# A change to a kernel

A Trainium2 kernel in Tile. Each change is traced through the code before it is run; then its result is given, and at the end why.

## The inputs

From the reference program:

~~~python
D_MODEL = 1024
BATCH = 1
SEQ = 512
DEPTH = 1
N_META = 16
POOL_WIDTH = D_MODEL
POOL_GROUPS = 4
POOL_GROUP_DIM = POOL_WIDTH // POOL_GROUPS
POOL_WINDOWS = (2, 4, 8, 16)
SSM_EXPAND = 2
D_INNER = SSM_EXPAND * D_MODEL
SSM_HEAD_DIM = 64
SSM_HEADS = D_INNER // SSM_HEAD_DIM
SSM_GROUPS = 8
HEADS_PER_GROUP = SSM_HEADS // SSM_GROUPS
D_STATE = 128
CONV_WIDTH = 4
CHUNK = 128
D_XBC = D_INNER + 2 * SSM_GROUPS * D_STATE
D_FF = 4 * D_MODEL
N_BRANCHES = 2
EPS = 1e-5
OFF_POOL = 0
OFF_Z = OFF_POOL + POOL_WIDTH
OFF_XBC = OFF_Z + D_INNER
OFF_DT = OFF_XBC + D_XBC
OFF_GATE = OFF_DT + SSM_HEADS
IN_COLS = OFF_GATE + N_BRANCHES * D_MODEL
kernel_name = "hybrid_pool_ssd_gated_parallel"
_drawn_inputs = setup_inputs
def setup_inputs(seed: int = 0) -> dict:
    key = jax.random.key(seed)
    ks = jax.random.split(key, 24)
    f32 = jnp.float32
    nrm = lambda k, shape, s: jax.random.normal(k, shape, f32) * s
    dt_init = jnp.exp(jax.random.uniform(ks[9], (DEPTH, SSM_HEADS), f32, np.log(1e-3), np.log(1e-1)))
    return {
        "x": nrm(ks[0], (BATCH, SEQ, D_MODEL), 1.0),
        "meta_tokens": nrm(ks[1], (N_META, D_MODEL), 1.0),
        "mix_norm_w": 1.0 + nrm(ks[2], (DEPTH, D_MODEL), 0.02),
        "w_in": nrm(ks[3], (DEPTH, D_MODEL, IN_COLS), D_MODEL ** -0.5),
        "b_gate": nrm(ks[4], (DEPTH, N_BRANCHES * D_MODEL), 0.02),
        "pool_w_group": nrm(ks[5], (DEPTH, POOL_GROUPS, POOL_GROUP_DIM, POOL_GROUP_DIM), POOL_GROUP_DIM ** -0.5),
        "pool_scale": 1.0 + nrm(ks[6], (DEPTH, POOL_WIDTH), 0.02),
        "w_pool_up": nrm(ks[7], (DEPTH, POOL_WIDTH, D_MODEL), POOL_WIDTH ** -0.5),
        "conv_w": nrm(ks[8], (DEPTH, CONV_WIDTH, D_XBC), CONV_WIDTH ** -0.5),
        "conv_b": nrm(ks[10], (DEPTH, D_XBC), 0.02),
        "dt_bias": dt_init + jnp.log(-jnp.expm1(-dt_init)),
        "a_log": jnp.log(jax.random.uniform(ks[11], (DEPTH, SSM_HEADS), f32, 1.0, 16.0)),
        "d_skip": 1.0 + nrm(ks[12], (DEPTH, SSM_HEADS), 0.02),
        "ssd_norm_w": 1.0 + nrm(ks[13], (DEPTH, D_INNER), 0.02),
        "w_ssd_out": nrm(ks[14], (DEPTH, D_INNER, D_MODEL), D_INNER ** -0.5),
        "w_o": nrm(ks[15], (DEPTH, D_MODEL, D_MODEL), D_MODEL ** -0.5),
        "mlp_norm_w": 1.0 + nrm(ks[16], (DEPTH, D_MODEL), 0.02),
        "w_ff1": nrm(ks[17], (DEPTH, D_MODEL, D_FF), D_MODEL ** -0.5),
        "w_ff2": nrm(ks[18], (DEPTH, D_FF, D_MODEL), 0.5 * D_FF ** -0.5),
        "final_norm_w": 1.0 + nrm(ks[19], (D_MODEL,), 0.02),
    }
def setup_inputs(seed=0):
    import zlib
    import numpy as np
    out = dict(_drawn_inputs(seed))
    spreads = {}
    factors = {'mix_norm_w': 3.344,
     'b_gate': 8.0,
     'pool_scale': 6.852,
     'conv_b': 24.968,
     'd_skip': 64.0,
     'ssd_norm_w': 48.392,
     'mlp_norm_w': 16.776,
     'final_norm_w': 8.091}
    for name, (base, spread) in spreads.items():
        noise = np.random.default_rng([zlib.crc32(name.encode()), seed]).standard_normal(out[name].shape)
        drawn = base * np.exp(spread * noise) if base else spread * noise
        out[name] = __import__('jax').numpy.asarray(drawn.astype(out[name].dtype))
    for name, factor in factors.items():
        out[name] = (out[name] * factor).astype(out[name].dtype)
    return out
~~~

## The kernel

This version passes the check below. Parts that the changes do not touch are left out, as marked.

~~~python
from contextlib import ExitStack, nullcontext
import numpy as np
import concourse.bass as bass
from concourse import mybir
from concourse._compat import with_exitstack
from concourse.masks import make_identity
F32 = mybir.dt.float32
F32R = mybir.dt.float32r
AF = mybir.ActivationFunctionType
ALU = mybir.AluOpType
P = 128
D = 1024
SEQ = 512
NM = 16
L = SEQ + NM
HALF = L // 2
NK = D // P
G = 8
R = 4
HEADS = 32
DI = 2048
FF = 4096
EPS = 1e-5
WIN = (2, 4, 8, 16)
OFF_Z = 1024
OFF_XBC = 3072
OFF_DT = 7168
OFF_GATE = 7200
V_MIX, V_BG, V_PS, V_CW, V_CB, V_DS, V_SN, V_MN, V_DTB, V_AL = (
    0, 8, 24, 32, 160, 192, 208, 224, 232, 233)
V_N = 234
GATES_FIRST = 4
GATE_AT = {1: 4, 2: 5, 3: 6}
POOL_ORDER = (3, 2, 1, 0)
MERGE = (0, 4, 1, 5, 2, 6, 3, 7)
WO_ORDER = [(q, i) for q in ("b11", "b12", "b22") for i in range(2)]
WARM = 9
SKIP = 8
TN = (L - SKIP) // 2
SUMS_AT = (1, 2, 3, 5)
@with_exitstack
def kernel_body(ctx: ExitStack, tc, xT, x, w, vec, fnw, out):
    nc = tc.nc
    act, dve, pe, pool = nc.scalar, nc.vector, nc.tensor, nc.gpsimd
    const = ctx.enter_context(tc.tile_pool(name="const", bufs=1, side="left"))
    wp = ctx.enter_context(tc.tile_pool(name="wp", bufs=4, side="left"))
    dram = ctx.enter_context(tc.tile_pool(name="dram", bufs=1, space=bass.MemoryType.DRAM))
    psa = ctx.enter_context(tc.tile_pool(name="psa", bufs=2, space=bass.MemoryType.PSUM))
    psb = ctx.enter_context(tc.tile_pool(name="psb", bufs=4, space=bass.MemoryType.PSUM))
    nblk = [0]
    def block_tiles():
        b = nblk[0]
        nblk[0] += 1
        return (b, wp.tile([P, 1024], F32, tag="raw", name=f"raw{b}", bufs=3),
                wp.tile([P, 1024], F32R, tag="whi", name=f"whi{b}"),
                wp.tile([P, 1024], F32R, tag="wlo", name=f"wlo{b}"))
    def block_load(t, c):
        nc.sync.dma_start(t[1][:, c], w[t[0], :, c])
    def block_part(t, c):
        block_load(t, c)
        block_split(t, c)
    def block_split(t, c):
        b, raw, hi, lo = t
        act.copy(hi[:, c], raw[:, c])
        dve.tensor_tensor(lo[:, c], raw[:, c], hi[:, c].bitcast(F32), op=ALU.subtract)
    def block():
        t = block_tiles()
        block_part(t, slice(0, 1024))
        return t[2:]
    def raw_block():
        b = nblk[0]
        nblk[0] += 1
        t = wp.tile([P, 1024], F32, tag="raw", name=f"raw{b}", bufs=3)
        nc.sync.dma_start(t, w[b])
        return t
    def split_form(src, c, name):
        hi = wp.tile([P, 1024], F32R, tag="whi", name=f"whi{name}")
        lo = wp.tile([P, 1024], F32R, tag="wlo", name=f"wlo{name}")
        act.copy(hi[:, c], src[:, c])
        dve.tensor_tensor(lo[:, c], src[:, c], hi[:, c].bitcast(F32), op=ALU.subtract)
        return hi, lo
    def units():
        while True:
            hi, lo = block()
            for j in range(NK):
                yield hi[:, j * P : (j + 1) * P], lo[:, j * P : (j + 1) * P]
    def mm3s(ps, pairs, first=True, last=True):
        for n, ((ah, al), (bh, bl)) in enumerate(pairs):
            pe.matmul(ps, ah, bh, start=first and n == 0, stop=False)
            pe.matmul(ps, ah, bl, start=False, stop=False)
        for n, ((ah, al), (bh, bl)) in enumerate(pairs):
            pe.matmul(ps, al, bh, start=False, stop=last and n == len(pairs) - 1)
    ident = const.tile([P, P], F32, name="ident")
    make_identity(nc, ident)
    ones_r = const.tile([P, P], F32R, name="ones_r")
    ones_f = const.tile([P, P], F32, name="ones_f")
    dve.memset(ones_f, 1.0)
    dve.tensor_copy(ones_r, ones_f)
    tri = const.tile([P, P], F32, name="tri")
    pool.affine_select(out=tri, in_=ones_f, compare_op=ALU.is_ge, fill=0.0, base=0,
                       pattern=[[1, P]], channel_multiplier=-1)
    sel = const.tile([P, 2, P], F32, name="sel")
    dve.tensor_copy(sel[:, 0, :], ident[:, P - 1 : P].to_broadcast([P, P]))
    dve.tensor_copy(sel[:, 1, :], ident[:, NM - 1 : NM].to_broadcast([P, P]))
    eps = const.tile([P, 1], F32, name="eps")
    dve.memset(eps, EPS)
    vs = const.tile([P, V_N], F32, name="vs")
    nc.scalar.dma_start(vs, vec)
    def col(off, i, n=P):
        return vs[:n, off + i : off + i + 1]
    dtok = const.tile([P, 2, 4, HEADS], F32, name="dtok")
    dtm = const.tile([NM, 2, HEADS], F32, name="dtm")
    dec = const.tile([P, 4, HEADS], F32, name="dec")
    cdec = const.tile([P, 4, HEADS], F32, name="cdec")
    decm = const.tile([NM, HEADS], F32, name="decm")
    u_stack = ExitStack()
    up = u_stack.enter_context(tc.tile_pool(name="up", bufs=1, side="left"))
    uh = [up.tile([P, 64 + SEQ], F32R, name=f"uh{k}")[:, 64 - NM :] for k in range(NK)]
    ul = [up.tile([P, 64 + SEQ], F32R, name=f"ul{k}")[:, 64 - NM :] for k in range(NK)]
    gc_stack = ExitStack()
    gc = gc_stack.enter_context(tc.tile_pool(name="gc", bufs=2, side="left", reuse_waits="tile"))
    m1p = ctx.enter_context(tc.tile_pool(name="m1p", bufs=1, side="right", reuse_waits="tile"))
    m1 = [m1p.tile([P, SEQ], F32, tag=f"m1_{d}", name=f"m1_{d}") for d in range(NK)]
    def psum2(name):
        return psa.tile([P, 1024], F32, tag="mm", name=name)
    def psum1(name):
        return psb.tile([P, 512], F32, tag="s", name=name)
    def proj_step(outs, k, wblk, rhs):
        wh, wl = (t[:, k * P : (k + 1) * P] for t in wblk)
        for o, c in outs:
            pe.matmul(o, wh, rhs[0][k][:, c], start=k == 0, stop=False)
            pe.matmul(o, wh, rhs[1][k][:, c], start=False, stop=False)
        for o, c in outs:
            pe.matmul(o, wl, rhs[0][k][:, c], start=False, stop=k == NK - 1)
    def proj(outs, wblk, rhs):
        for part in range(2):
            for k in range(NK):
                wt = wblk[part][:, k * P : (k + 1) * P]
                for o, c in outs:
                    pe.matmul(o, wt, rhs[0][k][:, c], start=part == 0 and k == 0, stop=part == 1 and k == NK - 1)
                    if part == 0:
                        pe.matmul(o, wt, rhs[1][k][:, c], start=False, stop=False)
    def wide(ps, skip=0):
        h = (L - skip) // 2
        runs = [(ps[:, 512 - h : 512], slice(skip, skip + h)),
                (ps[:, 512 : 512 + h], slice(skip + h, L))]
        return runs, ps[:, 512 - h : 512 + h]
    def narrow(ps):
        return [(ps, slice(NM, L))]
    pre_stack = ExitStack()
    pre = pre_stack.enter_context(tc.tile_pool(name="pre", bufs=1, side="right"))
    xt = [pre.tile([P, L], F32, name=f"xt{k}") for k in range(NK)]
    xh = [pre.tile([P, 64 + SEQ], F32R, name=f"xh{k}")[:, 64 - NM :] for k in range(NK)]
    xl = [pre.tile([P, 64 + SEQ], F32R, name=f"xl{k}")[:, 64 - NM :] for k in range(NK)]
    pre.tile([P, 24], F32, name="x_pad")
    rsb = pre.tile([P, L], F32, name="rsb")
    q = pre.tile([P, L], F32, name="q")
    X, U = (xh, xl), (uh, ul)
    H = HEADS
    HF = (slice(0, HALF), slice(HALF, L))
# ... lines 161 to 165 left out
    wdt = pre.tile([P, NK, H], F32, name="wdt")
    wB, wC = block_tiles(), block_tiles()
    e32 = pre.tile([P, 2 * H], F32, name="e32")[:, :H]
# ... lines 169 to 174 left out
    def x_load(k):
        nc.sync.dma_start(xt[k], xT[:, k, :])
    def x_split(k):
        act.activation(xh[k], xt[k], AF.Copy, scale=col(V_MIX, k))
        dve.scalar_tensor_tensor(xl[k], xt[k], col(V_MIX, k), xh[k].bitcast(F32),
                                 op0=ALU.mult, op1=ALU.subtract)
    def dt_step(kb):
        for i, run in enumerate(HF):
            for c in range(4):
                k = kb + c
                pe.matmul(pdt[i][c * H : (c + 1) * H, :HALF], wdt[:, k, :], xt[k][:, run],
                          start=kb == 0, stop=kb == 4, skip_group_check=True)
    def bc_step(k):
        proj_step(runsB, k, wB[2:], X)
        proj_step(runsC, k, wC[2:], X)
# ... lines 190 to 200 left out
    def square(k):
        if k == 0:
            act.activation(q, xt[k], AF.Square)
        else:
            s = pre.tile([P, L], F32, tag="sq", name=f"sq{k}", bufs=2)
            act.activation(s, xt[k], AF.Square)
            dve.tensor_tensor(q, q, s, op=ALU.add)
# ... lines 208 to 221 left out
    dts_ = pre.tile([P, L], F32, name="dtp")
# ... lines 223 to 225 left out
    for o, n, at in ((0, P, lambda c: NM + c * P), (P, NM, lambda c: 0)):
# ... lines 227 to 230 left out
    def col_sums(name, qt, n2, tags, bufs=1):
        qh = n2.tile(list(qt.shape), F32R, tag=tags[0], name=f"qh{name}", bufs=bufs)
        ql = n2.tile(list(qt.shape), F32R, tag=tags[1], name=f"ql{name}", bufs=bufs)
        act.copy(qh, qt)
        dve.tensor_tensor(ql, qt, qh.bitcast(F32), op=ALU.subtract)
        return qh, ql
    NT = L // 6
# ... lines 238 to 240 left out
    rs = pre.tile([NT, 6], F32, name="rs")
    rsh = pre.tile([NT, 6], F32R, name="rsh")
    rsl = pre.tile([NT, 6], F32R, name="rsl")
# ... lines 244 to 248 left out
    for t, name in ((rsh, "dgh"), (rsl, "dgl")):
        d = pre.tile([NT, 6, NT], F32R, tag="sq", name=name, bufs=2)
# ... lines 251 to 261 left out
    dp = dts.enter_context(tc.tile_pool(name="dp", bufs=1, side="right"))
    W = P + NM
    def dtile(name):
        return dp.tile([P, W], F32, name=name)
# ... lines 266 to 272 left out
    ea = dp.tile([P, 1], F32, name="ea")
# ... lines 274 to 288 left out
    acs_d = dram.tile([H, SEQ], F32, name="acs_d")
# ... lines 290 to 307 left out
    u_d = [dram.tile([P, 2 * TN], F32, name=f"u_d{k}") for k in range(NK)]
    def norm_u():
        for k in range(NK):
            dve.scalar_tensor_tensor(xt[k], xt[k], col(V_MIX, k), rsb, op0=ALU.mult, op1=ALU.mult)
            nc.gpsimd.dma_start(u_d[k], xt[k][:, SKIP:])
            act.copy(uh[k], xt[k])
            dve.tensor_tensor(ul[k], xt[k], uh[k].bitcast(F32), op=ALU.subtract)
    def conv(dst, src, ct):
        n = dst.shape[-1]
        e = src.shape[-1] - n
        act.activation(dst, src[:, e:], AF.Identity, bias=col(V_CB, ct), scale=col(V_CW, ct * 4 + 3))
        for j in range(1, 4):
            o = max(0, j - e)
            dve.scalar_tensor_tensor(dst[:, o:], src[:, e + o - j : e + n - j],
                                     col(V_CW, ct * 4 + 3 - j), dst[:, o:], op0=ALU.mult, op1=ALU.add)
        act.activation(dst, dst, AF.Silu)
    def group_tiles(g):
        xc = gc.tile([P, 2, L], F32, tag="xc", name=f"xc{g}")
        bt = gc.tile([P, L], F32, tag="bt", name=f"bt{g}")
        ct = gc.tile([P, SEQ], F32, tag="ct", name=f"ct{g}")
        zt = gc.tile([P, 2, SEQ], F32, tag="zt", name=f"zt{g}", bufs=1)
        return xc, bt, ct, zt
    def first_raw(name, ps, skip):
        r = pre.tile([P, L - skip], F32, tag="raw0", name=f"raw0_{name}", bufs=4)
        act.copy(r, ps)
        dve.tensor_tensor(r, r, rsb[:, skip:], op=ALU.mult)
        return r
    def group_proj(g, cur, gate=None):
        first = g == 0
        xc, bt, ct, zt = cur
# ... lines 338 to 349 left out
        ps = psum2(f"pz{g}")
# ... lines 351 to 361 left out
        yield
    def bc(ap, n):
        return ap.unsqueeze(len(ap.shape)).to_broadcast(list(ap.shape) + [n])
    def ssd(g, cur):
        xc, bt, ct, zt = cur
        hs = slice(R * g, R * g + R)
# ... lines 368 to 370 left out
        abc = gs.tile([P, R, SEQ], F32, tag="abc", name=f"abc{g}")
        abc_load[g] = nc.gpsimd.dma_start(abc, acs_d[hs, :].partition_broadcast(P))
        xdt = gs.tile([P, 4, R, 64], F32, tag="xdt", name=f"xdt{g}")
        xdtm = gs.tile([NM, R, 64], F32, tag="xdtm", name=f"xdtm{g}")
        btok = gs.tile([P, 3, P], F32, tag="btok", name=f"btok{g}")
        btm = gs.tile([NM, P], F32, tag="btm", name=f"btm{g}")
        ptb = psum1(f"ptb{g}")
        for c in range(3):
            pe.transpose(ptb[:, c * P : (c + 1) * P], bt[:, tok(c)], ident)
        pe.transpose(ptb[:NM, 3 * P :], bt[:, :NM], ident)
        act.copy(btok.rearrange("p c n -> p (c n)"), ptb[:, : 3 * P])
        act.copy(btm, ptb[:NM, 3 * P :])
        pm = psum1(f"ptm{g}")
        for i in range(2):
            pe.transpose(pm[:NM, i * P : (i + 1) * P], xc[:, i, :NM], ident)
        dve.tensor_tensor(xdtm, pm[:NM, :256].rearrange("p (r d) -> p r d", r=R),
                          bc(dtm[:, 0, hs], 64), op=ALU.mult)
        for b in range(2):
            pt = psum1(f"ptx{g}_{b}")
            for c in range(2):
                for i in range(2):
                    o = c * 256 + i * P
                    pe.transpose(pt[:, o : o + P], xc[:, i, tok(2 * b + c)], ident)
            dve.tensor_tensor(xdt[:, 2 * b : 2 * b + 2, :, :],
                              pt.rearrange("p (c r d) -> p c r d", c=2, r=R),
                              bc(dtok[:, 0, 2 * b : 2 * b + 2, hs], 64), op=ALU.mult)
        xdd = gs.tile([P, 3, R, 64], F32, tag="xdd", name=f"xdd{g}")
        xddm = gs.tile([NM, R, 64], F32, tag="xddm", name=f"xddm{g}")
        dve.tensor_tensor(xddm, xdtm, bc(decm[:, hs], 64), op=ALU.mult)
        dve.tensor_tensor(xdd, xdt[:, :3, :, :], bc(dec[:, :3, hs], 64), op=ALU.mult)
        eb = gs.tile([P, 2, SEQ], F32, tag="eb", name=f"eb{g}")
        ap = abc.rearrange("p (i j) l -> p i j l", j=2)
        for j in range(2):
            js = slice(64 * j, 64 * j + 64)
            act.activation(eb[js, :, :], ap[js, :, j, :], AF.Exp)
        dm = abc.rearrange("p r (c l) -> p r c l", c=4)
        for r in range(R):
            for c in range(4):
                if r < 2:
                    act.activation(dm[:, r, c, :], dm[:, r, c, :], AF.Relu, scale=-1.0,
                                   bias=dtok[:, 1, c, R * g + r : R * g + r + 1])
                else:
                    dve.tensor_scalar(dm[:, r, c, :], dm[:, r, c, :], dtok[:, 1, c, R * g + r : R * g + r + 1],
                                      0.0, op0=ALU.subtract, op1=ALU.min)
        def decay():
            act.activation(abc[:, :2], abc[:, :2], AF.Exp, scale=-1.0)
            return act.activation(abc[:, 2:], abc[:, 2:], AF.Exp)
# ... lines 418 to 423 left out
        cbm = gs.tile([P, 4, P], F32, tag="cbm", name=f"cbm{g}")
        dve.tensor_tensor(cbm, pc.rearrange("p (c l) -> p c l", c=4),
                          tri.unsqueeze(1).to_broadcast([P, 4, P]), op=ALU.mult)
        st = [gs.tile([P, R, 64], F32, tag=f"st{c}", name=f"st{c}_{g}") for c in range(4)]
# ... lines 428 to 433 left out
        y_first[g] = st0 = act.copy(flat(st[0]), pv[0])
# ... lines 435 to 440 left out
        masked[g] = dve.tensor_tensor(dm, dm, cbm.unsqueeze(1).to_broadcast([P, R, 4, P]), op=ALU.mult)
        yield
        yt = gs.tile([P, 2, SEQ], F32, tag="yt", name=f"yt{g}")
# ... lines 444 to 461 left out
        sq = gs.tile([P, 2, SEQ], F32, tag="eb", name=f"sqg{g}")
        squared[g] = act.activation(sq, yt, AF.Square)
# ... lines 464 to 469 left out
        rs = gs.tile([P, SEQ], F32, tag="cbm", name=f"rs{g}")
        act.activation(rs, pn, AF.Sqrt, bias=eps, scale=1.0 / 256)
        for c in range(4):
            dve.reciprocal(rs[:, ctok(c)], rs[:, ctok(c)])
        yield
        for i in range(2):
            y = yt[:, i, :]
            dve.scalar_tensor_tensor(y, y, col(V_SN, 2 * g + i), rs, op0=ALU.mult, op1=ALU.mult)
            yh = yp.tile([P, SEQ], F32R, tag="yh", name=f"yh{g}_{i}")
            yl = yp.tile([P, SEQ], F32R, tag="yl", name=f"yl{g}_{i}")
            act.copy(yh, y)
            dve.tensor_tensor(yl, y, yh.bitcast(F32), op=ALU.subtract)
            ys.append((yh, yl))
        yield
    done, abc_load, masked, y_first, squared = {}, {}, {}, {}, {}
    def weave(a, b, n):
        end = object()
        a = [a]
        while a or b:
            for s in [a] + [b] * n:
                if s and next(s[0], end) is end:
                    s.pop(0)
    def gate_pool(d, first=False):
        ps = psum2(f"pgp{d}")[:, :SEQ]
        proj(narrow(ps), block(), X if first else U)
        if first:
            dve.tensor_tensor(m1[d], ps, rsb[:, NM:], op=ALU.mult)
        act.activation(m1[d], m1[d] if first else ps, AF.Sigmoid, bias=col(V_BG, d))
# ... lines 498 to 506 left out
    gs = gc_stack.enter_context(tc.tile_pool(name="gs", bufs=1, side="left", reuse_waits="tile"))
    yp = ctx.enter_context(tc.tile_pool(name="yp", bufs=8, side="right", reuse_waits="tile"))
    acc_stack = ExitStack()
    accp = acc_stack.enter_context(tc.tile_pool(name="accp", bufs=1, side="right", reuse_waits="tile"))
    acc = [accp.tile([P, SEQ], F32, tag=f"acc{d}", name=f"acc{d}") for d in range(NK)]
    ys = []
    def ssd_out(d, ps, ks):
        wh, wl = block()
        cs = [slice(n * P, (n + 1) * P) for n in range(len(ks))]
        mm3s(ps, [((wh[:, c], wl[:, c]), ys[k]) for c, k in zip(cs, ks)])
    def out_half():
        for dd in range(4):
            ps = psum2(f"pso{dd}")
            for i in range(2):
                ssd_out(2 * dd + i, ps[:, i * SEQ : (i + 1) * SEQ], range(8))
                act.copy(acc[2 * dd + i], ps[:, i * SEQ : (i + 1) * SEQ])
                yield
    def out_part():
        un = units()
        for d in range(NK):
            ps = psum2(f"psp{d}")[:, :SEQ]
            mm3s(ps, [(next(un), ys[k]) for k in range(8, 14)])
            dve.tensor_tensor(acc[d], acc[d], ps, op=ALU.add)
            yield
    ts_stack = ExitStack()
    tsp = ts_stack.enter_context(tc.tile_pool(name="tsp", bufs=1, side="right", reuse_waits="tile"))
    t_d = {(n, p, k): dram.tile([P, 2 * TN], F32R, name=f"t_d{n}{p}{k}")
           for n in ("13", "42") for p in "hl" for k in range(4)}
    one, two = slice(0, TN), slice(TN, 2 * TN)
    def sums_of_u(k, g):
        a, b = (tsp.tile([P, 2 * TN], F32, tag=t, name=f"{t}{k}") for t in ("ua", "ub"))
        with tc.issue_after(abc_load[g].ins):
            for t, kk in ((a, k), (b, k + 4)):
                nc.gpsimd.dma_start(t, u_d[kk])
# ... lines 541 to 547 left out
        for src, n in ((a, "13"), (b, "42")):
            hi, lo = (tsp.tile([P, 2 * TN], F32R, tag=f"t{p}", name=f"t{p}{n}{k}") for p in "hl")
# ... lines 550 to 557 left out
    for g in range(G):
# ... lines 559 to 562 left out
        if g in SUMS_AT:
            fill.append(sums_of_u(SUMS_AT.index(g), g))
        weave(ssd(g, cur), fill, 2 if g == 4 else 1)
        cur = nxt
    gc_stack.close()
    ts_stack.close()
    gp_stack = ExitStack()
    gtp = gp_stack.enter_context(tc.tile_pool(name="gtp", bufs=2, side="left", reuse_waits="tile"))
    pool_stack = ExitStack()
    gp = pool_stack.enter_context(tc.tile_pool(name="gp", bufs=2, side="left", reuse_waits="tile"))
    tf = pool_stack.enter_context(tc.tile_pool(name="tf", bufs=1, side="left", reuse_waits="tile"))
    yps, last = {}, {}
    def pool_tile(t):
        win = WIN[t // 2]
        ps = psum2(f"pp{t}")
        skip = min(NM - win, NM - 4)
        runs, view = wide(ps, skip)
        proj(runs, block(), U)
        u = gp.tile([P, L], F32, tag="pu", name=f"pu{t}")
        act.copy(u[:, skip:], view)
        return averaged(t, u)
    def averaged(t, u):
        win = WIN[t // 2]
        s, wdt, lo_ = u, 1, min(NM - win, NM - 4)
        while wdt < win:
            o = gp.tile([P, L], F32, tag="pw", name=f"pw{t}_{wdt}")
            lo2 = lo_ + wdt
            dve.tensor_tensor(o[:, lo2:], s[:, lo2:], s[:, lo_ : L - wdt], op=ALU.add)
            s, lo_, wdt = o, lo2, 2 * wdt
        dve.scalar_tensor_tensor(s[:, NM:], s[:, NM:], 1.0 / win, u[:, NM:],
                                 op0=ALU.mult, op1=ALU.subtract)
        ph = gp.tile([P, SEQ], F32R, tag="ph", name=f"ph{t}", bufs=3)
        pl_ = gp.tile([P, SEQ], F32R, tag="pl", name=f"pl{t}", bufs=3)
        act.copy(ph, s[:, NM:])
        dve.tensor_tensor(pl_, s[:, NM:], ph.bitcast(F32), op=ALU.subtract)
        return ph, pl_
    def pool_pair(p):
        a1, a2 = raw_block(), raw_block()
        sm = tf.tile([P, 1024], F32, tag="sm", name=f"sm{p}")
        h1, h2, both = slice(0, 512), slice(512, 1024), slice(0, 1024)
        fa = split_form(a1, both, f"A{p}")
        dve.tensor_tensor(sm[:, h1], a2[:, h1], a2[:, h2], op=ALU.add)
        dve.tensor_tensor(sm[:, h2], sm[:, h1], a1[:, h1], op=ALU.subtract)
        fs = split_form(sm, both, f"S{p}")
        dve.tensor_tensor(a1[:, h1], a1[:, h1], a2[:, h1], op=ALU.subtract)
        dve.tensor_tensor(a1[:, h2], a1[:, h2], sm[:, h2], op=ALU.subtract)
        fd = split_form(a1, both, f"D{p}")
        fb = split_form(a2, h2, f"B{p}")
        r1, r2 = (gp.tile([P, L], F32, tag="pu", name=f"pu{2 * p + i}") for i in range(2))
        x = psum2(f"pxx{p}")[:, :TN]
        y, z = (psum1(f"p{i}{p}")[:, :TN] for i in "yz")
        c1, c2 = slice(SKIP, SKIP + TN), slice(SKIP + TN, L)
        u1, u2 = (lambda k: (uh[k][:, c1], ul[k][:, c1])), (lambda k: (uh[k][:, c2], ul[k][:, c2]))
        form = lambda n, c: lambda k: (T[n, "h", k][:, c], T[n, "l", k][:, c])
        def product(*a):
            with tc.issue_after(last[p].ins) if p in last else nullcontext():
                multiply(*a)
        def multiply(ps, wf, c, f, start, stop, k0=0):
            for low in range(2):
                for k in range(4):
                    wt = wf[low][:, 512 * c + k * P : 512 * c + (k + 1) * P]
                    bh, bl = f(k0 + k)
                    last[p] = pe.matmul(ps, wt, bh, start=start and not low and k == 0,
                                        stop=stop and low == 1 and k == 3, skip_group_check=True)
                    if not low:
                        pe.matmul(ps, wt, bl, start=False, stop=False, skip_group_check=True)
        product(x, fa, 0, u1, True, False)
        act.copy(r1[:, c1], x)
        product(y, fa, 1, u1, True, True, 4)
        dve.tensor_tensor(r1[:, c1], r1[:, c1], y, op=ALU.add)
        product(x, fs, 1, form("42", two), False, False)
        act.copy(r1[:, c2], x)
        product(z, fs, 0, form("13", one), True, False)
        act.copy(r2[:, c2], z)
        product(x, fd, 0, form("13", two), False, False)
        dve.tensor_tensor(r2[:, c2], r2[:, c2], x, op=ALU.add)
        product(z, fd, 1, u2, False, True, 4)
        dve.tensor_tensor(r1[:, c2], r1[:, c2], z, op=ALU.add)
        first = averaged(2 * p, r1)
        product(x, fb, 1, form("42", one), False, True)
        act.copy(r2[:, c1], x)
        return [first, averaged(2 * p + 1, r2)]
    def pool_mix(gi, pooled, wgb):
        ps = [psum1(f"pg{gi}_{j}") for j in range(2)]
        wh, wl = wgb
        for j in range(2):
            os = [(gi % 2) * 512 + k * 256 + j * P for k in range(2)]
            mm3s(ps[j], [((wh[:, o : o + P], wl[:, o : o + P]), pooled[k]) for k, o in enumerate(os)])
        for j in range(2):
            t = 2 * gi + j
            h = yp.tile([P, SEQ], F32R, tag="yh", name=f"yph{t}")
            l = yp.tile([P, SEQ], F32R, tag="yl", name=f"ypl{t}")
            act.activation(h, ps[j], AF.Copy, scale=col(V_PS, t))
            dve.scalar_tensor_tensor(l, ps[j], col(V_PS, t), h.bitcast(F32),
                                     op0=ALU.mult, op1=ALU.subtract)
            yps[t] = (h, l)
    def gate_ssd(d):
        ps = psum1(f"pgs{d}")
        proj(narrow(ps), block(), U)
        gt = gtp.tile([P, SEQ], F32, tag="gt", name=f"gs{d}")
        act.activation(gt, ps, AF.Sigmoid, bias=col(V_BG, NK + d))
        return gt
    T = {i: tf.tile([P, 2 * TN], F32R, name="t{}{}{}".format(*i)) for i in t_d}
    for i, t in T.items():
        nc.gpsimd.dma_start(t, t_d[i])
    pend = [pool_tile(2 * POOL_ORDER[0] + i) for i in range(2)]
    un = units()
    for d in range(NK):
        ps = psum2(f"psl{d}")[:, :SEQ]
        mm3s(ps, [(next(un), ys[k]) for k in (14, 15)])
        dve.tensor_tensor(acc[d], acc[d], ps, op=ALU.add)
    wgb = block()
    gate_pool(NK - 1)
    for n, gi in enumerate(POOL_ORDER):
        if n == 0:
            pool_mix(gi, pend, wgb)
            nxt = pool_pair(POOL_ORDER[1])
            continue
        pend, nxt = nxt, pool_pair(POOL_ORDER[n + 1]) if n < 3 else None
        if n == 2:
            wgb = block()
        if n == 3:
            gts = [gate_ssd(MERGE[0])]
        with tc.issue_after(last[POOL_ORDER[n + 1]].ins) if n < 3 else nullcontext():
            pool_mix(gi, pend, wgb)
    pool_stack.close()
    wo_stack = ExitStack()
    wop = wo_stack.enter_context(tc.tile_pool(name="wop", bufs=1, side="right", reuse_waits="tile"))
    mg_stack = ExitStack()
    mgp = mg_stack.enter_context(tc.tile_pool(name="mgp", bufs=1, side="right", reuse_waits="tile"))
    T1, T2 = slice(0, 256), slice(256, 512)
    F = {}
    def halves(names, src, hi, lo, cs):
        act.copy(hi[:, cs], src)
        dve.tensor_tensor(lo[:, cs], src, hi[:, cs].bitcast(F32), op=ALU.subtract)
        for n, name in enumerate(names):
            c = slice(cs.start + 256 * n, cs.start + 256 * (n + 1))
            F[name] = (hi[:, c], lo[:, c])
    a1h = [mgp.tile([P, SEQ], F32R, name=f"a1h{i}") for i in range(2)]
    a1l = mgp.tile([P, SEQ], F32R, name="a1l")
    def factor11(k, lo):
        hi = a1h[k // 2][:, 256 * (k % 2) : 256 * (k % 2) + 256]
        halves([("A11", k)], acc[k][:, T1], hi, lo, T1)
    def lows(k):
        if k == 0:
            return [mgp.tile([P, SEQ], F32R, name=f"l0_{i}") for i in range(3)]
        return [p.tile([P, SEQ], F32R, tag=f"{t}{d}", name=f"l{k}_{t}{d}")
                for p, t in ((m1p, "m1_"), (accp, "acc")) for d in (k - 1, k + 3)]
    def factors(d):
# ... lines 712 to 725 left out
        for names, t, name, lo in ((("S1", "S2"), s12, "sa", ls[0]), (("A12", "A22"), a2, "a2", ls[1]),
                                   (("S4", "S3"), s43, "sb", ls[2])):
            hi = mgp.tile([P, SEQ], F32R, name=f"{name}h{k}")
            halves([(n, k) for n in names], t, hi, lo, slice(0, SEQ))
    woq = {}
    def wo_load(name, i, pool=wop):
        b = nblk[0]
        nblk[0] += 1
        t = pool.tile([P, 1024], F32, name=f"wo{name}_{i}")
        nc.sync.dma_start(t, w[b])
        woq[name, i] = t
    def split(src):
        hi = wp.tile([P, 1024], F32R, tag="whi", name=f"shi{nsplit[0]}")
        lo = wp.tile([P, 1024], F32R, tag="wlo", name=f"slo{nsplit[0]}")
        nsplit[0] += 1
        act.copy(hi, src)
        dve.tensor_tensor(lo, src, hi.bitcast(F32), op=ALU.subtract)
        return hi, lo
    nsplit = [0]
    def wo_sum(o, a, b):
        for i in range(2):
            dve.tensor_tensor(woq[o, i], woq[a, i], woq[b, i], op=ALU.add)
    ks = [2 * gi + i for gi in POOL_ORDER for i in range(2)]
# ... lines 749 to 754 left out
        ps = psum2(f"pup{d}")[:, :SEQ]
# ... lines 756 to 760 left out
        dve.tensor_tensor(acc[d], acc[d], gts[n], op=ALU.mult)
        dve.tensor_tensor(m1[d], m1[d], ps, op=ALU.mult)
        dve.tensor_tensor(acc[d], acc[d], m1[d], op=ALU.add)
# ... lines 764 to 766 left out
    hp_ = ctx.enter_context(tc.tile_pool(name="hp", bufs=1, side="left", reuse_waits="tile"))
    ht = hp_.tile([P, 4, D], F32, name="ht")
    ssum = hp_.tile([P, 4, 2], F32, name="ssum")
    fw = hp_.tile([P, D], F32, name="fw")
# ... lines 771 to 774 left out
    wo2p = wo2_stack.enter_context(tc.tile_pool(name="wo2p", bufs=1, side="left", reuse_waits="tile"))
    for i in range(2):
        wo_load("b21", i, wo2p)
    vh = [yp.tile([P, SEQ], F32R, tag="yh", name=f"vh{k}") for k in range(NK)]
    vl = [yp.tile([P, SEQ], F32R, tag="yl", name=f"vl{k}") for k in range(NK)]
    def wo_prod(ps, name, wts, start, stop, ts=(0, 1)):
        for low in range(2):
            for t in ts:
                for b, wt in enumerate(wts):
                    for k2 in range(2):
                        k = 2 * b + k2
                        ah, al = (h[:, t * P : (t + 1) * P] for h in F[name, k])
                        m = wt[low][:, k2 * 512 : (k2 + 1) * 512]
                        pe.matmul(ps[t], ah, m, start=bool(start and not low and k == 0), stop=bool(stop and low and k == 3),
                                  skip_group_check=True)
                        if not low:
                            pe.matmul(ps[t], al, m, start=False, stop=False, skip_group_check=True)
    def onto(T, half, pst, op, t=None):
        cs = slice(half * 512, (half + 1) * 512)
        if t is None:
            o = ht[:, 2 * T : 2 * T + 2, cs]
            src = pst.rearrange("p (t d) -> p t d", t=2)
        else:
            o, src = ht[:, 2 * T + t, cs], pst
        dve.tensor_tensor(o, o, src, op=op)
    ADD, SUB = ALU.add, ALU.subtract
    junk = m1[3]
    def square_sums(T, half):
        cs = slice(half * 512, (half + 1) * 512)
        for t in (2 * T, 2 * T + 1):
            act.activation(junk, ht[:, t, cs], AF.Square, accum_out=ssum[:, t, half : half + 1])
    def turn(pts, T, half, ts=(0, 1)):
        for kk in range(4):
            k = 4 * half + kk
            for t in ts:
                o = (kk % 2) * 256 + t * P
                pe.transpose(pts[kk // 2][:, o : o + P], ht[:, 2 * T + t, k * P : (k + 1) * P], ident)
    def turned(pts, T, half):
        for kk in range(4):
            k = 4 * half + kk
            src = pts[kk // 2][:, (kk % 2) * 256 : (kk % 2) * 256 + 256]
            o = slice(256 * T, 256 * T + 256)
            act.activation(vh[k][:, o], src, AF.Copy, scale=col(V_MN, k))
            dve.scalar_tensor_tensor(vl[k][:, o], src, col(V_MN, k), vh[k][:, o].bitcast(F32),
                                     op0=ALU.mult, op1=ALU.subtract)
    def banks(name):
        return [psum1(f"{name}{i}") for i in range(2)]
    def wo_split(name):
        return [split(woq[name, i]) for i in range(2)]
# ... lines 824 to 870 left out
    def ff1_begin(c, f):
        wh, wl = block()
        return psum1(f"pf{c}_{f}"), wh, wl
    def ff1_part(p, ks, first, last):
        ps, wh, wl = p
        cs = [slice(k * P, (k + 1) * P) for k in ks]
        mm3s(ps, [((wh[:, c], wl[:, c]), (vh[k], vl[k])) for c, k in zip(cs, ks)], first, last)
# ... lines 878 to 890 left out
    tmp = ctx.enter_context(tc.tile_pool(name="tmp", bufs=1, side="left", reuse_waits="tile"))
    hid = ctx.enter_context(tc.tile_pool(name="hid", bufs=2, side="right", reuse_waits="tile"))
    fa = ctx.enter_context(tc.tile_pool(name="fa", bufs=1, side="right"))
    qp = ctx.enter_context(tc.tile_pool(name="qp", bufs=6, side="left", reuse_waits="tile"))
    m2 = fa.tile([P, 4], F32, name="m2")
    be = fa.tile([P, 4], F32, name="be")
    fs = fa.tile([P, 4, 3], F32, name="fs")
    A12, A22, A11, S1, S2, S4, S3 = range(7)
    NC = 8
    rel = {}
    def quarter(tag):
        b = nblk[0]
        nblk[0] += 1
        t = qp.tile([P, 1024], F32, tag="quarter", name=f"{tag}{b}")
        nc.sync.dma_start(t, w[b])
        return t
    def ff1_tile(c, f):
# ... lines 908 to 913 left out
        if f == 0:
            rel[c] = tmp.tile([P, 2, 4, 256], F32, tag="relu", name=f"r{c}")
# ... lines 916 to 922 left out
        hh = hid.tile([P, 2, 7, 256], F32R, tag="hh", name=f"hh{c}")
        hl = hid.tile([P, 2, 7, 256], F32R, tag="hl", name=f"hl{c}")
# ... lines 925 to 931 left out
        s = tmp.tile([P, 2, 4, 256], F32, tag="sums", name=f"s{c}")
# ... lines 933 to 938 left out
        rel[c] = (hh, hl)
    def prod(ps, c, seg, wt, first, last, ts=(0, 1)):
        hh, hl = rel[c]
        for low in range(2):
            for t in ts:
                st = slice(t * P, (t + 1) * P)
                for p in range(2):
                    m = wt[low][:, p * 512 : (p + 1) * 512]
                    pe.matmul(ps[t], hh[:, p, seg, st], m, start=bool(first and not low and p == 0),
                              stop=bool(last and low and p == 1), skip_group_check=True)
                    if not low:
                        pe.matmul(ps[t], hl[:, p, seg, st], m, start=False, stop=False, skip_group_check=True)
# ... lines 951 to 954 left out
    def sum_of(a, b, name, out=None):
        t = out if out is not None else qp.tile([P, 1024], F32, tag="quarter", name=name)
        dve.tensor_tensor(t, a, b, op=ADD)
        return t
    def squares(t, c, n):
        act.activation(junk[:, : c.stop - c.start], ht[:, t, c], AF.Square, accum_out=fs[:, t, n : n + 1])
    outs = {}
    def finish(t, n):
        rt = fa.tile([P, 2], F32, name=f"rt{t}")
# ... lines 964 to 979 left out
    dve.tensor_tensor(be, m2, m2, op=ALU.mult)
    dve.tensor_scalar(be, be, EPS, None, op0=ALU.mult)
    for t in range(4):
        dve.tensor_scalar(ht[:, t, :], ht[:, t, :], m2[:, t : t + 1], None, op0=ALU.mult)
    def filler():
        if order:
            ff1_tile(*order.pop(0))
# ... lines 987 to 1021 left out
    for t in range(4):
        T, st = t // 2, slice((t % 2) * P, (t % 2 + 1) * P)
        n = 0
        for half in range(2):
            parts = [(0, 512)] if half == 0 or t < 3 else [(0, 256), (256, 256)]
            for a, m in parts:
# ... lines 1028 to 1043 left out
                if t not in outs:
                    outs[t] = tmp.tile([P, D], F32, tag=("relu", "sums")[t % 2], name=f"out{t}")
# ... lines 1046 to 1049 left out
def _weight_blocks(i):
    w_in, w_g, w_up = i["w_in"][0], i["pool_w_group"][0], i["w_pool_up"][0]
    w_so, w_o, f1, f2 = i["w_ssd_out"][0], i["w_o"][0], i["w_ff1"][0], i["w_ff2"][0]
    blocks = []
    def cols(m, c):
        a = m[:, c : c + P]
        return a.reshape(NK, P, P).transpose(1, 0, 2).reshape(P, NK * P)
    def put(b):
        blocks.append(b)
    wdt = w_in[:, OFF_DT : OFF_DT + HEADS].reshape(NK, P, HEADS).transpose(1, 0, 2).reshape(P, NK * HEADS)
    put(np.concatenate([wdt, np.zeros((P, 1024 - NK * HEADS), wdt.dtype)], 1))
    def group(g, gate_d=None):
        for t in (16 + g, 24 + g, 2 * g, 2 * g + 1):
            put(cols(w_in, OFF_XBC + t * P))
        if gate_d is not None:
            gate(gate_d)
        for j in range(2):
            put(cols(w_in, OFF_Z + (2 * g + j) * P))
    def wg(b):
        put(w_g[2 * b : 2 * b + 2].reshape(2, 2, P, 256).transpose(2, 0, 1, 3).reshape(P, 1024))
    def gate(d):
        put(cols(w_in, OFF_GATE + d * P))
    def pieces(ks):
        u = [w_so[k * P : (k + 1) * P, d * P : (d + 1) * P] for d in range(NK) for k in ks]
        return [np.concatenate(u[j : j + NK], 1) for j in range(0, len(u), NK)]
    group(0)
    for d in range(GATES_FIRST):
        gate(d)
    for g in range(G - 1):
        if g == 4:
            for d in range(NK):
                put(cols(w_so[:D], d * P))
        group(g + 1, GATE_AT.get(g))
    blocks += pieces(range(8, 14))
    for t in range(2):
        put(cols(w_in, (2 * POOL_ORDER[0] + t) * P))
    blocks += pieces((14, 15))
    wg(POOL_ORDER[0] // 2)
    gate(NK - 1)
    for n in range(4):
        for k in ((1, 2) if n == 0 else (n + 2,) if n == 1 else ()):
            for i in range(2):
                put(cols(w_in, (2 * POOL_ORDER[k] + i) * P))
        if n == 3:
            gate(NK + MERGE[0])
        if n == 2:
            wg(POOL_ORDER[n] // 2)
    def wo(name, i):
        put(rows(w_o, 2 * (name[1] == "2") + i, int(name[2] == "2")))
    def rows(m, k2, half):
        a = m[k2 * 2 * P : (k2 + 1) * 2 * P, half * 512 : (half + 1) * 512]
        return a.reshape(2, P, 512).transpose(1, 0, 2).reshape(P, 1024)
# ... lines 1102 to 1109 left out
    def quarter(c, k, half):
        a = [f2[(4 * c + 2 * p + k) * P : (4 * c + 2 * p + k + 1) * P, half * 512 : (half + 1) * 512]
             for p in range(2)]
        return np.concatenate(a, 1)
    def quarters(c):
        for k, half in ((1, 0), (1, 1), (0, 1), (0, 0)):
            put(quarter(c, k, half))
    ff = list(range(32))
    def ff1():
        if ff:
            put(cols(f1, ff.pop(0) * P))
# ... lines 1121 to 1127 left out
def _vectors(i):
    c = lambda a: a.reshape(-1, P).T
    cw = i["conv_w"][0]
    parts = [
        c(i["mix_norm_w"][0]), c(i["b_gate"][0]), c(i["pool_scale"][0]),
        cw.T.reshape(32, P, 4).transpose(1, 0, 2).reshape(P, 128),
        c(i["conv_b"][0]), c(np.repeat(i["d_skip"][0], 64)), c(i["ssd_norm_w"][0]),
        c(i["mlp_norm_w"][0]),
        np.tile(i["dt_bias"][0], P // HEADS)[:, None], np.tile(i["a_log"][0], P // HEADS)[:, None],
    ]
    return np.ascontiguousarray(np.concatenate(parts, 1))
def kernel(**inputs):
# ... lines 1140 to 1153 left out
    args = [nc.dram_tensor(n, a.shape, mybir.dt.from_np(a.dtype), kind="ExternalInput").ap()
            for n, a in arrays.items()]
    args.append(nc.dram_tensor("out_dram", (SEQ, D), F32, kind="ExternalOutput").ap())
# ... lines 1157 to 1161 left out
~~~

## The check

Each version is built for the chip and then run in the instruction-level simulator with its race detector on. The run must end, and the outputs must be finite and agree with the reference within bounds. A version can fail by a data race, a semaphore race, a deadlock, NaN or inf, wrong values, a read of memory that it has not written, or a refusal by the build. The simulator fills memory that was never written with NaN and refuses most reads of bytes that still belong to an earlier tile. Tile gives a tile its slot at its first write; tiles of one tag take their slots in the order in which the code first writes them, while other ready work may be reordered; a deadlock over slots is found when the kernel is built.

## Change 1, to the kernel above

~~~diff
--- before.py
+++ after.py
@@ -38,6 +38,8 @@
 SKIP = 8
 TN = (L - SKIP) // 2
 SUMS_AT = (1, 2, 3, 5)
+PARTS = ([(d, range(8, 12)) for d in range(2)] + [(d, range(12, 14)) for d in range(2)]
+         + [(d, range(8, 14)) for d in range(2, NK)])
 @with_exitstack
 def kernel_body(ctx: ExitStack, tc, xT, x, w, vec, fnw, out):
     nc = tc.nc
@@ -379,7 +381,7 @@
             pe.transpose(ptb[:, c * P : (c + 1) * P], bt[:, tok(c)], ident)
         pe.transpose(ptb[:NM, 3 * P :], bt[:, :NM], ident)
         act.copy(btok.rearrange("p c n -> p (c n)"), ptb[:, : 3 * P])
-        act.copy(btm, ptb[:NM, 3 * P :])
+        b_meta[g] = act.copy(btm, ptb[:NM, 3 * P :])
         pm = psum1(f"ptm{g}")
         for i in range(2):
             pe.transpose(pm[:NM, i * P : (i + 1) * P], xc[:, i, :NM], ident)
@@ -397,7 +399,7 @@
         xdd = gs.tile([P, 3, R, 64], F32, tag="xdd", name=f"xdd{g}")
         xddm = gs.tile([NM, R, 64], F32, tag="xddm", name=f"xddm{g}")
         dve.tensor_tensor(xddm, xdtm, bc(decm[:, hs], 64), op=ALU.mult)
-        dve.tensor_tensor(xdd, xdt[:, :3, :, :], bc(dec[:, :3, hs], 64), op=ALU.mult)
+        x_decayed[g] = dve.tensor_tensor(xdd, xdt[:, :3, :, :], bc(dec[:, :3, hs], 64), op=ALU.mult)
         eb = gs.tile([P, 2, SEQ], F32, tag="eb", name=f"eb{g}")
         ap = abc.rearrange("p (i j) l -> p i j l", j=2)
         for j in range(2):
@@ -481,7 +483,7 @@
             dve.tensor_tensor(yl, y, yh.bitcast(F32), op=ALU.subtract)
             ys.append((yh, yl))
         yield
-    done, abc_load, masked, y_first, squared = {}, {}, {}, {}, {}
+    done, abc_load, masked, y_first, squared, b_meta, x_decayed = {}, {}, {}, {}, {}, {}, {}
     def weave(a, b, n):
         end = object()
         a = [a]
@@ -522,11 +524,24 @@
                 act.copy(acc[2 * dd + i], ps[:, i * SEQ : (i + 1) * SEQ])
                 yield
     def out_part():
-        un = units()
-        for d in range(NK):
-            ps = psum2(f"psp{d}")[:, :SEQ]
-            mm3s(ps, [(next(un), ys[k]) for k in range(8, 14)])
-            dve.tensor_tensor(acc[d], acc[d], ps, op=ALU.add)
+        def pieces():
+            for n in range(6):
+                t = block_tiles()
+                block_load(t, slice(0, 1024))
+                with tc.issue_after(b_meta[G - 1].ins) if n == 1 else nullcontext():
+                    act.copy(t[2], t[1])
+                with tc.issue_after(x_decayed[G - 1].ins) if n == 1 else nullcontext():
+                    dve.tensor_tensor(t[3], t[1], t[2].bitcast(F32), op=ALU.subtract)
+                for j in range(NK):
+                    c = slice(j * P, (j + 1) * P)
+                    yield t[2][:, c], t[3][:, c]
+        un, ps = pieces(), {}
+        for d, ks in PARTS:
+            if d not in ps:
+                ps[d] = psum2(f"psp{d}")[:, :SEQ]
+            mm3s(ps[d], [(next(un), ys[k]) for k in ks], ks[0] == 8, ks[-1] == 13)
+            if ks[-1] == 13:
+                dve.tensor_tensor(acc[d], acc[d], ps[d], op=ALU.add)
             yield
     ts_stack = ExitStack()
     tsp = ts_stack.enter_context(tc.tile_pool(name="tsp", bufs=1, side="right", reuse_waits="tile"))
@@ -571,14 +586,14 @@
     pool_stack = ExitStack()
     gp = pool_stack.enter_context(tc.tile_pool(name="gp", bufs=2, side="left", reuse_waits="tile"))
     tf = pool_stack.enter_context(tc.tile_pool(name="tf", bufs=1, side="left", reuse_waits="tile"))
-    yps, last = {}, {}
+    yps, last, copied = {}, {}, {}
     def pool_tile(t):
         win = WIN[t // 2]
         ps = psum2(f"pp{t}")
         skip = min(NM - win, NM - 4)
         runs, view = wide(ps, skip)
         proj(runs, block(), U)
-        u = gp.tile([P, L], F32, tag="pu", name=f"pu{t}")
+        u = gp.tile([P, L], F32, tag="pu", name=f"pu{t}", bufs=4)
         act.copy(u[:, skip:], view)
         return averaged(t, u)
     def averaged(t, u):
@@ -589,11 +604,14 @@
             lo2 = lo_ + wdt
             dve.tensor_tensor(o[:, lo2:], s[:, lo2:], s[:, lo_ : L - wdt], op=ALU.add)
             s, lo_, wdt = o, lo2, 2 * wdt
-        dve.scalar_tensor_tensor(s[:, NM:], s[:, NM:], 1.0 / win, u[:, NM:],
+        dve.scalar_tensor_tensor(u[:, NM:], s[:, NM:], 1.0 / win, u[:, NM:],
                                  op0=ALU.mult, op1=ALU.subtract)
+        return t, u
+    def pooled_halves(t, s, copied=None):
         ph = gp.tile([P, SEQ], F32R, tag="ph", name=f"ph{t}", bufs=3)
         pl_ = gp.tile([P, SEQ], F32R, tag="pl", name=f"pl{t}", bufs=3)
-        act.copy(ph, s[:, NM:])
+        with tc.issue_after(copied.ins) if copied is not None else nullcontext():
+            act.copy(ph, s[:, NM:])
         dve.tensor_tensor(pl_, s[:, NM:], ph.bitcast(F32), op=ALU.subtract)
         return ph, pl_
     def pool_pair(p):
@@ -608,7 +626,7 @@
         dve.tensor_tensor(a1[:, h2], a1[:, h2], sm[:, h2], op=ALU.subtract)
         fd = split_form(a1, both, f"D{p}")
         fb = split_form(a2, h2, f"B{p}")
-        r1, r2 = (gp.tile([P, L], F32, tag="pu", name=f"pu{2 * p + i}") for i in range(2))
+        r1, r2 = (gp.tile([P, L], F32, tag="pu", name=f"pu{2 * p + i}", bufs=4) for i in range(2))
         x = psum2(f"pxx{p}")[:, :TN]
         y, z = (psum1(f"p{i}{p}")[:, :TN] for i in "yz")
         c1, c2 = slice(SKIP, SKIP + TN), slice(SKIP + TN, L)
@@ -633,7 +651,7 @@
         product(x, fs, 1, form("42", two), False, False)
         act.copy(r1[:, c2], x)
         product(z, fs, 0, form("13", one), True, False)
-        act.copy(r2[:, c2], z)
+        copied[p] = act.copy(r2[:, c2], z)
         product(x, fd, 0, form("13", two), False, False)
         dve.tensor_tensor(r2[:, c2], r2[:, c2], x, op=ALU.add)
         product(z, fd, 1, u2, False, True, 4)
@@ -665,7 +683,7 @@
     T = {i: tf.tile([P, 2 * TN], F32R, name="t{}{}{}".format(*i)) for i in t_d}
     for i, t in T.items():
         nc.gpsimd.dma_start(t, t_d[i])
-    pend = [pool_tile(2 * POOL_ORDER[0] + i) for i in range(2)]
+    pend = [pooled_halves(*pool_tile(2 * POOL_ORDER[0] + i)) for i in range(2)]
     un = units()
     for d in range(NK):
         ps = psum2(f"psl{d}")[:, :SEQ]
@@ -683,6 +701,7 @@
             wgb = block()
         if n == 3:
             gts = [gate_ssd(MERGE[0])]
+        pend = [pooled_halves(*a, copied[POOL_ORDER[n + 1]] if n < 3 else None) for a in pend]
         with tc.issue_after(last[POOL_ORDER[n + 1]].ins) if n < 3 else nullcontext():
             pool_mix(gi, pend, wgb)
     pool_stack.close()
@@ -1069,8 +1088,8 @@
         put(w_g[2 * b : 2 * b + 2].reshape(2, 2, P, 256).transpose(2, 0, 1, 3).reshape(P, 1024))
     def gate(d):
         put(cols(w_in, OFF_GATE + d * P))
-    def pieces(ks):
-        u = [w_so[k * P : (k + 1) * P, d * P : (d + 1) * P] for d in range(NK) for k in ks]
+    def pieces(parts):
+        u = [w_so[k * P : (k + 1) * P, d * P : (d + 1) * P] for d, ks in parts for k in ks]
         return [np.concatenate(u[j : j + NK], 1) for j in range(0, len(u), NK)]
     group(0)
     for d in range(GATES_FIRST):
@@ -1080,10 +1099,10 @@
             for d in range(NK):
                 put(cols(w_so[:D], d * P))
         group(g + 1, GATE_AT.get(g))
-    blocks += pieces(range(8, 14))
+    blocks += pieces(PARTS)
     for t in range(2):
         put(cols(w_in, (2 * POOL_ORDER[0] + t) * P))
-    blocks += pieces((14, 15))
+    blocks += pieces([(d, (14, 15)) for d in range(NK)])
     wg(POOL_ORDER[0] // 2)
     gate(NK - 1)
     for n in range(4):
~~~

### Trace

1. Hunks in order.
- `PARTS` is a new module constant.
- `b_meta[g]` and `x_decayed[g]` keep an ACT and a DVE instruction of `ssd`. Both dicts are created beside `done`.
- `out_part` gets its own block generator (`raw`, `whi`, `wlo`) and a dict of `mm` PSUM tiles, with two accumulations open at once.
- `copied` is a new dict. Both `pu` sites get `bufs=4`.
- `averaged` writes its result into `u` and returns `(t, u)`. `pooled_halves` makes `ph`/`pl` later, behind `copied`.
- `pool_pair` records `copied[p]`. Two call sites convert the tuples.
- `_weight_blocks.pieces` takes (d, ks) pairs.

2. Does `PARTS` cover each product once? Entries: (0, 8..11), (1, 8..11), (0, 12..13), (1, 12..13), then d = 2..7 with 8..13. Units are 4+4+2+2+36 = 48, or six blocks of eight. The kernel's `range(6)` times `NK` gives 48, so `next(un)` never runs dry. The host's `for d, ks in parts for k in ks` emits units in the same order. Block 0 is d=0 k=8..11, then d=1 k=8..11. Block 1 is d=0 k=12,13, d=1 k=12,13, then d=2 k=8..11. The last block ends at d=7 k=13. The second call, `[(d, (14, 15)) for d in range(NK)]`, rebuilds the former list of 16 units, which `units()` reads in that order.

3. Can block numbers slip? `block_tiles()` takes `nblk` when first drawn. `weave` always advances `s[0]` of the fill list, so fills run one after another, and the printed `ssd` lines draw no block. On the host the six blocks lie between `group(7)` and the pool columns, so the count meets `pool_tile` six blocks on, as before.

4. Do the flags still sum correctly? d=0 first part: `first = ks[0] == 8` true, `last` false, so start only on k=8. d=0 second part: first false, last true (13), so no start and a stop on the last matmul. d=2..7: both true. `ps[0]` and `ps[1]` are separate two-bank `mm` tiles and each uses only its first bank. The Trainium skill (PSUM) says a starting matmul clears written bits only in its own bank and quadrants. The start for d=1 therefore leaves d=0's partial sum intact, and the later part adds to it. The add into `acc[d]` comes only under `if ks[-1] == 13`, after the whole sum.

5. Could two open `mm` tiles deadlock with `bufs=2`? The next `psum2` in code order, `psp2` or one in a left-out line of `ssd`, waits for `ps[0]`. Closing `ps[0]` needs `ys[12]`, `ys[13]` and block 1. The first two come from group 6: the old first trip already read `ys[13]`. Block 1 waits on `b_meta[7]` and `x_decayed[7]`, both set before the first printed yield of `ssd(7)`, so before `ps[0]` is first written. Neither needs a later `mm` tile. Hence `ps[0]` can close and `psp2` follows. The left-out `ssd` lines are not guessed at.

6. Do the dict entries exist when read? Block 1 is drawn at the third trip of `out_part`, since trips 1 and 2 use 4+4 units of block 0. `weave` steps `ssd` first each round. By then `ssd(7)` has traced the lines that set both. The conditional evaluates `b_meta[G - 1]` only when `n == 1`.

7. Do the edges bind the intended engines? `b_meta` is an ACT copy guarding `act.copy(t[2], t[1])`. `x_decayed` is a DVE op guarding the DVE subtraction. Both edges point to instructions traced earlier. They are order-only edges; data waits for the DMA and for `hi` still come from tile dependencies. `block_load` writes all of `t[1]`, the copy writes all of `t[2]`, and the subtraction writes all of `t[3]`, before any matmul reads them.

8. Is the in-place `u[:, NM:]` write safe? `dve.scalar_tensor_tensor(u[:, NM:], s[:, NM:], 1.0 / win, u[:, NM:], ...)` has output and second input at identical addresses, element for element; `s` is always a `pw` tile because every window is at least 2. No shifted overlap arises. All operands are fp32 SBUF from partition 0, so same quadrant. For win=16, `lo_` goes 0, 1, 3, 7, 15, so `s[:, 16:]` is written. For win=8 it goes 8, 9, 11, 15; for win=2, 12 then 13. Nothing reads old `u` afterwards: in `pool_pair`, `averaged(2 * p, r1)` follows the last add to `r1`, and `r2` is averaged after its last copy.

9. Do `pu` slots last long enough? Order of first writes: pu6, pu7, pu4, pu5, pu2, pu3, pu0, pu1. With four slots, pu2/pu3 wait for pu6/pu7, split before the loop. pu0/pu1, traced at n=2, wait for pu4/pu5, split at n=1 behind `copied[1]`. `copied[1]` belongs to pair 1 and needs pu3's slot, which pu7 frees. No cycle.

10. Do `ph`/`pl` with three slots cycle? The order is 6, 7, 4, 5, 2, 3, 0, 1. ph5 waits for ph6, read by the n=0 mix; ph2 waits for ph7, same mix; ph3 waits for ph4, read by the n=1 mix. That mix follows `last[1]`, which does not depend on pair 2's halves. At n=2 the copies wait for `copied[0]`, whose pair needs only pu4/pu5 freed at n=1. At n=3 the argument is `None`. `copied` sits on ACT, as does the guarded copy.

11. Types at the call sites: the initial `pend` holds halves and n=0 mixes them before `continue`. For n=1..3 `pend` holds `(t, u)` tuples, converted just before `pool_mix`. `pooled_halves(*a, copied[...])` fills `t, s, copied`. No tuple reaches a matmul.

12. Space grows by two 2112-byte `pu` slots, 4224 bytes. Pool phase left side: const about 6496, wp 45056, up 36864, gtp 4096, gp 8448+4224+6144+6144 = 24960, tf 4096+33280 = 37376; sum 154848. Right: m1 16384, yp 32768, acc 16384; sum 65536. Total 220384, against 216160 before.

13. The Trainium skill (SBUF) gives about 208 KiB, 212992 bytes, after a 16 KiB scratch, yet the passing phase already holds 216160. So this build reserves less. The FF phase fixes a better floor: const 6496, wp 45056, hp 20512, tmp 16384, qp 24576, m1 16384, yp 32768, hid 57344, fa about 256, giving 219776. The merge phase, with `up` and `gtp` open for gates, has 219488. The pool phase's new sum is 608 bytes above the FF sum already accepted and 8992 below the physical 229376. The exact reserve is not printed, so a small doubt over fit remains.

14. Weighing: arithmetic, block order, flags and slot chains all close. The riskiest new access is the resumed accumulation in `ps[0]` and `ps[1]`, closed by separate banks and by `ks[0] == 8, ks[-1] == 13`. The chief remaining doubts are the SBUF limit and left-out `ssd` lines between the two open tiles. The forecast is that the version passes.

Verdict before the run: it passes the check (chance of passing: 84 in 100).

### Result

The version passed the check.

## Why change 1 passed

A near version deadlocked:

~~~text
DeadlockException: Deadlock detected!
Tile pw5_2_5222 (needed by I-5223, InstTensorTensor from kernel.py::605) is waiting for a slot of tag 'pw' of pool 'gp' (bufs=2); all of that tag's slots are held by pw4_4_5204, pw5_1_5220.
Tile raw83_5552 (needed by I-5555, InstDMACopy from kernel.py::60) is waiting for a slot of tag 'raw' of pool 'wp' (bufs=3); all of that tag's slots are held by raw80_5388, raw81_5390, raw82_5515.
Tile pu3_5253 (needed by I-5308, InstTensorCopy from kernel.py::654) is waiting for a slot of tag 'pu' of pool 'gp' (bufs=2); all of that tag's slots are held by pu2_5252, pu5_5118.
[cut]
~~~

From that version to this one:

~~~diff
--- before.py
+++ after.py
@@ -594,5 +594,5 @@
         runs, view = wide(ps, skip)
         proj(runs, block(), U)
-        u = gp.tile([P, L], F32, tag="pu", name=f"pu{t}")
+        u = gp.tile([P, L], F32, tag="pu", name=f"pu{t}", bufs=4)
         act.copy(u[:, skip:], view)
         return averaged(t, u)
@@ -605,7 +605,7 @@
             dve.tensor_tensor(o[:, lo2:], s[:, lo2:], s[:, lo_ : L - wdt], op=ALU.add)
             s, lo_, wdt = o, lo2, 2 * wdt
-        dve.scalar_tensor_tensor(s[:, NM:], s[:, NM:], 1.0 / win, u[:, NM:],
+        dve.scalar_tensor_tensor(u[:, NM:], s[:, NM:], 1.0 / win, u[:, NM:],
                                  op0=ALU.mult, op1=ALU.subtract)
-        return t, s
+        return t, u
     def pooled_halves(t, s, copied=None):
         ph = gp.tile([P, SEQ], F32R, tag="ph", name=f"ph{t}", bufs=3)
@@ -627,5 +627,5 @@
         fd = split_form(a1, both, f"D{p}")
         fb = split_form(a2, h2, f"B{p}")
-        r1, r2 = (gp.tile([P, L], F32, tag="pu", name=f"pu{2 * p + i}") for i in range(2))
+        r1, r2 = (gp.tile([P, L], F32, tag="pu", name=f"pu{2 * p + i}", bufs=4) for i in range(2))
         x = psum2(f"pxx{p}")[:, :TN]
         y, z = (psum1(f"p{i}{p}")[:, :TN] for i in "yz")
~~~

The easiest break is holding pooled results while the next pair is computed. At n=1, tiles 4 and 5 are split only after `pool_pair(1)` is traced, and `pooled_halves` puts the `ph4` copy behind `copied[1]`, `act.copy(r2[:, c2], z)`.

In the near version `return t, s` handed out a `pw` tile. The message shows `pw5_2` waiting while `pw4_4` and `pw5_1` hold both slots. `pw4_4` is tile 4's result, freed only by the split behind `copied[1]`. That copy is the InstTensorCopy needing `pu3`, and `pu2` and `pu5` hold both `pu` slots. `pu5` is still needed by tile 5's averaging, which needs `pw5_2`. The cycle closes. The message names the three waits; the link through `copied[1]` comes from the code. The `raw83` wait is likely a consequence.

Now the result goes into `u[:, NM:]`, so every `pw` tile dies inside `averaged`. `bufs=4` lets `pu2`/`pu3` take the slots of `pu6`/`pu7`, split before the loop, while `pu4`/`pu5` are held. In place with two slots, `pu3` would likely wait for a `pu4`/`pu5` release behind `copied[1]` itself (not run). The deciding rule, from the message and code: a slot must not need for its release an instruction that waits for that slot.

On a chip. No chip run of this version is shown, and a pass in the simulator leaves that open.

The trace in hindsight. The forecast was right. Step 9 decided it: its `pu` order and the release through `pu7` recount correctly. The `pw` tag, on which the near version stuck, was never followed as a slot chain; step 8 notes only that "`s` is always a `pw` tile" and that the result moves to `u`. Step 10's `ph` chain recounts. Steps 12 and 13 recount to 220384, 216160, 608 and 8992 bytes; the result settles the fit, while the inference about the reserve stays unseen. Steps 5 and 6 assume that `out_part` is woven with group 7, in left-out lines; the pass settles the two open `mm` tiles for this build.

To carry over. When a change delays the last read of a rotating tile behind a later stage's instruction, follow every tag that holds the result or its inputs, and check that the later stage can get its slots before that read.
